# A change to a kernel

A Trainium2 kernel in raw Bass. Each change is traced through the code before it is run; then its result is given, and at the end why.

## The inputs

From the reference program:

~~~python
D_MODEL = 1024
BATCH = 1
SEQ = 256
DEPTH = 2
DEC_BATCH = 8
DEC_SEQ = 4
PAST_LEN = 2048
PAGE_SIZE = 128
A_WIDTH = D_MODEL
A_GROUPS = 8
A_GROUP_DIM = A_WIDTH // A_GROUPS
A_CHUNK = 128
R_HEADS = 4
R_QK_DIM = D_MODEL // R_HEADS
R_V_DIM = 2 * R_QK_DIM
R_QK_WIDTH = R_HEADS * R_QK_DIM
R_V_WIDTH = R_HEADS * R_V_DIM
R_CHUNK = 128
ROPE_BASE = 10000.0
IN_COLS = 2 * A_WIDTH + 2 * R_QK_WIDTH + 2 * R_V_WIDTH + 2 * D_MODEL
N_GROUPS = 4
EXPERTS_PER_GROUP = 8
N_EXPERTS = N_GROUPS * EXPERTS_PER_GROUP
TOP_K = 2
EXPERT_DIM = 256
EPS = 1e-6
kernel_name = "hybrid_gmlp_retention_hmoe_decode_step"
_drawn_inputs = setup_inputs
def setup_inputs(seed: int = 0) -> dict:
    key = jax.random.key(seed)
    ks = jax.random.split(key, 24)
    nrm = jax.random.normal
    D = D_MODEL
    f32 = jnp.float32
    return {
        "x_prompt": nrm(ks[0], (BATCH, SEQ, D), f32),
        "x_sample": nrm(ks[1], (DEC_BATCH, DEC_SEQ, D), f32),
        "state_ret": 0.05 * nrm(ks[2], (DEPTH, DEC_BATCH, R_HEADS, R_QK_DIM, R_V_DIM), f32),
        "c_prompt": nrm(ks[3], (BATCH, D), f32),
        "c_sample": nrm(ks[4], (DEC_BATCH, D), f32),
        "w_mod": 0.5 * D ** -0.5 * nrm(ks[5], (DEPTH, D, 6 * D), f32),
        "b_mod": 0.02 * nrm(ks[6], (DEPTH, 6 * D), f32),
        "norm1_g": 1.0 + 0.02 * nrm(ks[7], (DEPTH, D), f32),
        "w_in": D ** -0.5 * nrm(ks[8], (DEPTH, D, IN_COLS), f32),
        "ln_v_g": 1.0 + 0.02 * nrm(ks[9], (DEPTH, A_WIDTH), f32),
        "ln_v_b": 0.02 * nrm(ks[10], (DEPTH, A_WIDTH), f32),
        "w_s": A_CHUNK ** -0.5 * nrm(ks[11], (DEPTH, A_GROUPS, A_CHUNK, A_CHUNK), f32),
        "b_s": 1.0 + 0.02 * nrm(ks[12], (DEPTH, A_GROUPS, A_CHUNK), f32),
        "w_a_out": A_WIDTH ** -0.5 * nrm(ks[13], (DEPTH, A_WIDTH, D), f32),
        "w_b_out": R_V_WIDTH ** -0.5 * nrm(ks[14], (DEPTH, R_V_WIDTH, D), f32),
        "w_o": D ** -0.5 * nrm(ks[15], (DEPTH, D, D), f32),
        "norm2_g": 1.0 + 0.02 * nrm(ks[16], (DEPTH, D), f32),
        "w_router_group": D ** -0.5 * nrm(ks[17], (DEPTH, D, N_GROUPS), f32),
        "b_router_group": 0.01 * nrm(ks[18], (DEPTH, N_GROUPS), f32),
        "w_router_expert": D ** -0.5 * nrm(ks[19], (DEPTH, D, N_EXPERTS), f32),
        "b_router_expert": 0.01 * nrm(ks[20], (DEPTH, N_EXPERTS), f32),
        "w_gate": D ** -0.5 * nrm(ks[21], (DEPTH, N_EXPERTS, D, EXPERT_DIM), f32),
        "w_up": D ** -0.5 * nrm(ks[22], (DEPTH, N_EXPERTS, D, EXPERT_DIM), f32),
        "w_down": EXPERT_DIM ** -0.5 * nrm(ks[23], (DEPTH, N_EXPERTS, EXPERT_DIM, D), f32),
        "final_g": 1.0 + 0.02 * nrm(jax.random.fold_in(key, 99), (D,), f32),
    }
def setup_inputs(seed=0):
    import zlib
    import numpy as np
    out = dict(_drawn_inputs(seed))
    spreads = {}
    factors = {'ln_v_g': 2.761,
     'ln_v_b': 2.86,
     'b_s': 7.474,
     'norm2_g': 3.329,
     'b_router_group': 8.0,
     'b_router_expert': 6.963,
     'final_g': 2.856}
    for name, (base, spread) in spreads.items():
        noise = np.random.default_rng([zlib.crc32(name.encode()), seed]).standard_normal(out[name].shape)
        drawn = base * np.exp(spread * noise) if base else spread * noise
        out[name] = __import__('jax').numpy.asarray(drawn.astype(out[name].dtype))
    for name, factor in factors.items():
        out[name] = (out[name] * factor).astype(out[name].dtype)
    return out
~~~

## The kernel

This version passes the check below. Parts that the changes do not touch are left out, as marked.

~~~python
import math
from contextlib import ExitStack
import numpy as np
import concourse.bass as bass
from concourse import mybir
D = 1024
SEQ = 256
DEPTH = 2
NB, NT = 8, 4
NS = NB * NT
TOK = SEQ + NS
PAST = 2048
# ... lines 13 to 53 left out
    for n, step in enumerate(columns):
# ... lines 55 to 72 left out
STEPS = [layer_steps(l) for l in range(DEPTH)]
# ... lines 74 to 86 left out
SEVEN_TILES = ["m1", "m3", "c11", "m5", "m6", "m7", "m4"]
def seven(step):
    kind, i = step
    return kind in SEVEN_KINDS or kind in ("v", "b") and i >= 1
SEVEN_AT = {s: n for n, s in enumerate((l, s) for l in range(DEPTH) for s in STEPS[l] if seven(s))}
BENT_AT = {s: n for n, s in enumerate((l, s) for l in range(DEPTH) for s in STEPS[l] if seven(s) and s[0] in ("v", "u", "ga", "gr"))}
def tiles_of(step, l):
    kind, i = step
    if seven(step):
# ... lines 96 to 134 left out
for _l in range(DEPTH):
    if _l == 0:
        use((0, "ss1"), YBANK)
    for _s in STEPS[_l]:
# ... lines 139 to 142 left out
        for _t in tiles_of(_s, _l):
            if _t == "c11":
# ... lines 145 to 195 left out
    l, step = key
# ... lines 197 to 290 left out
def build(nc, stream, consts, params, x_in, c_in, gfin, y_out, state_out, state_sample_out, v_out):
    f32, i32 = mybir.dt.float32, mybir.dt.int32
    ALU, ACT, AX = mybir.AluOpType, mybir.ActivationFunctionType, mybir.AxisListType
    with ExitStack() as ctx:
        def sb(name, shape, dt=f32):
            return ctx.enter_context(nc.sbuf_tensor(name, shape, dt))
        def sem(name):
            return ctx.enter_context(nc.semaphore(name))
# ... lines 299 to 397 left out
        pt = X(2, TOK)
        rows4 = X(4, TOK)
        hid = X(4, 64)
        hidT = X(2 * P)
        yslot = X(D)
        first_xs = cut(yslot, KT, P)
        part = X(TOK)
        diag = cut(prm[:, bs_at:bs_at + 3 * 4 * P], 3 * 4, P)
        over_hid = cut(ovd[:, 2 * D:2 * D + 4 * 64], 4, 64)
        xs.append(W(place[0], KT, P))
        prod, ein, e2, oh8, oh8b = X(3, NE), X(3, 8), X(3, 8), X(3, 8), X(3, 8)
        g4, g4b, eg, col = X(3, 4), X(3, 4), X(3, 4), X(16, 3)
        oh12, cnt, slots, picked = X(2, 3, NE), X(3, NE), X(3, NE), X(3, NE)
        oh1, oh2 = oh12[:, 0, :, :], oh12[:, 1, :, :]
        diff, nbb, nn = X(NE), X(P), X(P)
        otf, obe, rowoff, vals, packed = X(4, NOVER), X(3, NE), X(NE), X(3, 4), X(2, 3)
        lgs = X(3, P)
        assert place[0] <= WORK
        slot_loaded = [sem(f"slot_loaded{r}") for r in range(RING)]
        rest_of_slot = [sem(f"rest_of_slot{r}") for r in range(RING)]
        half_read = sem("half_read")
        state_stored = [sem(f"state_stored{r}") for r in range(RING)]
        acc_ready = [sem(f"acc_ready{b}") for b in range(8)]
        acc_free = [sem(f"acc_free{b}") for b in range(8)]
        c_loaded = sem("c_loaded")
        x_loaded = sem("x_loaded")
        head_loaded = sem("head_loaded")
        rest_loaded = sem("rest_loaded")
        params_loaded = [sem(f"params_loaded{l}") for l in range(DEPTH)]
        head_next = sem("head_next")
        setup_done = sem("setup_done")
        silu_c_ready = sem("silu_c_ready")
        square_ready = sem("square_ready")
        sum_ready = sem("sum_ready")
        scale_ready = sem("scale_ready")
        scaled_ready = sem("scaled_ready")
        affine_ready = sem("affine_ready")
        samples_ready = sem("samples_ready")
        var_ready = sem("var_ready")
        rstd_ready = sem("rstd_ready")
        ln_ready = sem("ln_ready")
# ... lines 439 to 444 stand in the diff
        merged_ready = sem("merged_ready")
        mask_ready = sem("mask_ready")
        qm_zero = sem("qm_zero")
        qm_ready = sem("qm_ready")
        kzm_ready = sem("kzm_ready")
        rf_stored = sem("rf_stored")
        b_ready = sem("b_ready")
        x_ready = sem("x_ready")
        exp_in = sem("exp_in")
        exp_out = sem("exp_out")
        counts_ready = sem("counts_ready")
        offsets_ready = sem("offsets_ready")
        xs_ready = sem("xs_ready")
        over_xs_ready = sem("over_xs_ready")
        tables_ready = sem("tables_ready")
        sel_ready = sem("sel_ready")
        pt_ready = sem("pt_ready")
        silu_ready = sem("silu_ready")
        over_gu_loaded = sem("over_gu_loaded")
        over_down_loaded = sem("over_down_loaded")
        over_gu_made = sem("over_gu_made")
        over_hidden = sem("over_hidden")
        over_down_made = sem("over_down_made")
        over_sum_made = sem("over_sum_made")
        over_sum_taken = sem("over_sum_taken")
        y_ready = sem("y_ready")
        y_stored = sem("y_stored")
        def bank(key):
            return TILES[key][0]
        def wait_reads(eng, keys, free=None):
            least = {}
            for key in keys:
                b, u = TILES[key]
                least[b] = max(least.get(b, 0), u + 1)
            if free is not None:
                b, u = TILES[free]
                least[b] = max(least.get(b, 0), u)
            for b, value in least.items():
                if value > 0:
                    eng.wait_ge(acc_free[b], value)
        def wait_free(pe, key, reads=()):
            wait_reads(pe, reads, free=key)
            return ps[bank(key)]
        def wait_made(eng, key):
            b, u = TILES[key]
            eng.wait_ge(acc_ready[b], u + 1)
            return ps[b]
# ... lines 492 to 500 left out
        def part_of(w, kh, nh):
            half, cols = w.shape[1] // 2, w.shape[2] // 2
            return w[:, kh * half:(kh + 1) * half, nh * cols:(nh + 1) * cols]
        def weights_of(l, step):
            k_tiles = 2 * KT if step[0] == "b" else KT
            return cut(ring[LOAD_AT[l, step] % RING][:, :], k_tiles, SLOT // k_tiles)
# ... lines 507 to 550 left out
                elif HALVED[n] and HALVED[n - RING] and before[1][2] < 2:
                    sp.wait_ge(half_read, before[0] * PAIRS + before[1][1] + 1)
                else:
                    wait_made(sp, LAST_TILE[before])
                if HALVED[n]:
                    load_half(n, 0)
                    if HALVED[n - RING] and before[1][2] < 2:
                        wait_made(sp, LAST_TILE[before])
                    load_half(n, 1)
                else:
                    load(n)
            for half in range(4):
                sp.wait_ge(y_ready, 2 * half + 2)
                sp.dma_start(y_out[:, 2 * half:2 * half + 2, :], hT[:, 2 * half:2 * half + 2, :]).then_inc(y_stored, 16)
            sp.wait_ge(y_stored, 64)
            sp.wait_ge(rf_stored, 16 * HEADS * DEPTH)
        @block.gpsimd
        def _(pool):
            pool.memset(ones[:, :], 1.0).then_inc(setup_done, 1)
            pool.memset(novf[:, :], 0.0).then_inc(setup_done, 1)
            pool.wait_ge(rest_loaded, 32)
            def inverse_root(l, n):
                pool.wait_ge(var_ready, l * VARS + n + 1)
                if n >= 5:
                    pool.wait_ge(b_ready, l * B_DONE + n - 4)
                m = n % 2
                pool.tensor_tensor(rstd[:, m:m + 1], moments[:, m, 1:2], C("eps"), ALU.add)
                pool.drain()
                pool.tensor_tensor(rstd[:, m:m + 1], rstd[:, m:m + 1], C("half"), ALU.pow).then_inc(rstd_ready, 1)
            for l in range(DEPTH):
                if l > 0:
                    pool.wait_ge(x_ready, (norm_of(l, 1) - 1) * KT + 1)
                    pool.dma_start(prm[:, PFIRST:PW], params[l, :, PFIRST:PW]).then_inc(params_loaded[l], 16)
                pool.wait_ge(params_loaded[l], 16)
                wss = cut(R("wss"), 2, NS)
                mask = C("mixmask").rearrange("p (o t) -> p o t", o=1).broadcast_to([P, 2, NS])
                pool.tensor_tensor(wss, wss, mask, ALU.mult).then_inc(mask_ready, 1)
                wst = cut(R("wst"), 8, P)
                pool.affine_select(out=wst, in_=wst, compare_op=ALU.is_ge, fill=0.0, base=0,
                                   pattern=[[0, 8], [1, P]], channel_multiplier=-1).then_inc(mask_ready, 1)
# ... lines 591 to 596 stand in the diff
                        n_var = 2
                    elif step == ("lnfold", 1):
                        inverse_root(l, n_var)
                        n_var += 1
                        pool.wait_ge(ln_ready, l * LN_DONE + LN_DONE)
                        pool.dma_start(row(v_out, l), work[:, VV_AT + 2 * D:VV_AT + 2 * D + 2 * P]).then_inc(v_stored, 16)
                        pool.memset(prm[:, ln_at:ln_at + 2 * D], 0.0).then_inc(qm_zero, 1)
                    elif kind == "st":
                        if i == 0:
                            wait_reads(pool, [(l, ("kts", 0), "t")])
                        for b in range(2) if i == 0 else range(i + 1, min(i + 2, NB)):
                            if b >= 2:
                                wait_made(pool, (l, ("st", b - 2), f"1{HEADS - 1}"))
                            pool.tensor_tensor(kzm[:, b % 2, :], kzs[:, :], C("zetas")[:, b:b + 1].broadcast_to([P, DK]), ALU.mult).then_inc(kzm_ready, 1)
                    elif kind == "r1":
                        inverse_root(l, n_var)
                        n_var += 1
                    elif kind == "y":
                        inverse_root(l, n_var)
                        n_var += 1
                    elif kind == "ysum":
                        inverse_root(l, n_var)
                        n_var += 1
                    elif kind == "o":
                        for f in range(max(1, 4 * i), min(4 * i + 4, KT - 1)):
                            pool.wait_ge(square_ready, norm_of(l, 2) * KT + f + 1)
                            if f > 1:
                                pool.drain()
                            pool.tensor_tensor(square[2][:, 0, :], square[2][:, 0, :], square[2][:, f, :], ALU.add).then_inc(sum_ready, 1)
                assert n_var == VARS
                pool.wait_ge(tables_ready, l + 1)
                if l + 1 < DEPTH:
                    pool.dma_start(prm[:, 0:PFIRST], params[l + 1, :, 0:PFIRST]).then_inc(head_next, 16)
                first = pool.value_load(novi[0:1, 0:1], min_val=0, max_val=DEPTH * NOVER)
                number = pool.value_load(novi[0:1, 1:2], min_val=0, max_val=NOVER)
                with pool.If(number > 0):
                    wait_made(pool, (l, ("pair", 0), f"g{KT // 2 - 1}"))
                    with pool.Fori(0, number) as n:
                        o = first + n
                        gu = pool.value_load(otab[0:1, 0, bass.ds(n, 1)], min_val=0, max_val=LAYER_SLOTS - 1)
# ... lines 637 to 648 left out
        def _(pe):
# ... lines 650 to 669 left out
                w = cut(slot(l, step)[:, :], k_tiles, cols * P)
                for c in range(cols):
                    out = wait_free(pe, (l, step, f"c{c}"), reads if c == 0 else ())
                    for k in range(k_tiles):
                        last = mm(out[:, 0:TOK], w[:, k, c * P:c * P + P], act[:, k, :], k == 0, k == k_tiles - 1)
                    made(last, (l, step, f"c{c}"))
            def token_major(l, step):
                w = cut(slot(l, step)[:, :], KT, 512)
                m = norm_of(l, 1)
                for tt in range(2):
                    out = wait_free(pe, (l, step, f"p{tt}"))
                    for k in range(KT):
                        if step == ("v", 0) and tt == 0:
                            pe.wait_ge(affine_ready, m * KT + k + 1)
                        last = mm(out[:, :], hT[:, k, tt * P:tt * P + P], w[:, k, :], k == 0, k == KT - 1)
                    made(last, (l, step, f"p{tt}"))
                out = wait_free(pe, (l, step, "s"))
                if step == ("v", 0):
                    pe.wait_ge(samples_ready, m + 1)
                for k in range(KT):
                    for j in range(4):
                        last = mm(out[32 * j:32 * j + 32, 0:P], hT[:, k, SAMPLES], w[:, k, j * P:j * P + P],
                                  k == 0, k == KT - 1, skip_group_check=True)
                made(last, (l, step, "s"))
            def token_seven(l, step):
                w = cut(slot(l, step)[:, :], KT, 512)
                n = SEVEN_AT[l, step]
                s1, s4, s2, s3 = sums_h
                out = wait_free(pe, (l, step, "s"))
                for k in range(KT):
                    for j in range(4):
                        last = mm(out[32 * j:32 * j + 32, 0:P], hT[:, k, SAMPLES], w[:, k, j * P:j * P + P],
                                  k == 0, k == KT - 1, skip_group_check=True)
                made(last, (l, step, "s"))
                def product(name, tokens, kh, nh, fresh=True):
                    part = part_of(w, kh, nh)
                    out = wait_free(pe, (l, step, name))
                    for k in range(KT // 2):
                        last = mm(out[:, 0:2 * P], tokens[:, k, 0:P], part[:, k, :], fresh and k == 0, k == KT // 2 - 1, skip_group_check=True)
                    made(last, (l, step, name))
                product("m1", hT[:, 0:KT // 2, RIGHT], 0, 0)
# ... lines 711 to 723 stand in the diff
                slot(l, step)
                n, half = SEVEN_AT[l, step], w.shape[1] // 2
                s1, s4, s2, s3 = sums
                def product(name, tokens, kh, nh, fresh=True):
                    part = part_of(w, kh, nh)
                    wait_free(pe, (l, step, name))
                    out, width = out_of(l, step, name), tokens.shape[2]
                    for c in range(part.shape[2] // P):
                        for k in range(half):
                            last = mm(out[:, c, 0:width], part[:, k, c * P:c * P + P], tokens[:, k, :],
                                      fresh and c == 0 and k == 0, k == half - 1, skip_group_check=True)
                    made(last, (l, step, name))
                product("m1", act[:, 0:half, RIGHT], 0, 0)
# ... lines 737 to 749 stand in the diff
                    return
                l, step = pending.pop()
                key = (l, step, "modt")
                out = wait_free(pe, key, [(l, step, "modp")])
                buf = modp[:, MOD_TURN[step[1]] % 2, :]
                for c in range(4):
                    last = transposed(out[:, c * P:c * P + P], buf[:, c * P:c * P + P], C("ident"))
                made(last, key)
            def mod_product(l, step):
                w = cut(slot(l, step)[:, :], KT, 512)
                out = wait_free(pe, (l, step, "modp"))
                for half in range(2):
                    for j in range(4):
                        last = mm(out[32 * j:32 * j + 32, :], cT[:, 2 * j + half, :], w[:, 2 * j + half, :],
                                  half == 0, half == 1, skip_group_check=True)
                made(last, (l, step, "modp"))
                fold_pending()
                pending.append((l, step))
            def gather(keys, four, cols, at):
                for k in range(4 * four, 4 * four + 4):
                    out = wait_free(pe, keys[k % 4]) if at == 0 else ps[bank(keys[k % 4])]
                    for tt in range(2):
                        mm(out[:, at:at + cols.stop - cols.start], htok[:, tt, k * P:k * P + P], psel[:, tt, cols], tt == 0, False, skip_group_check=True)
                for k in range(4 * four, 4 * four + 4):
                    rows = slice(32 * (k % 4), 32 * (k % 4) + 32)
                    out = ps[bank(keys[k % 4])][:, at:at + cols.stop - cols.start]
                    last = mm(out, htok[rows, 2, four * P:four * P + P], psel[rows, 2, cols], False, True, skip_group_check=True)
                    if at + 2 * (cols.stop - cols.start) > 512:
                        made(last, keys[k % 4])
            def scatter(l, p, fts):
                for ft in fts:
                    key = (l, ("pair", p), f"c{ft}")
                    out = wait_free(pe, key)
                    made(mm(out[:, 0:TOK], yslot[:, ft * P:ft * P + P], pt[:, p % 2, :], True, True), key)
            def to_tiles(ap, n):
                return ap.rearrange("p (o e) -> p o e", o=1).broadcast_to([ap.shape[0], n, NE])
            pe.wait_ge(setup_done, 2)
            for l in range(DEPTH):
                for step in STEPS[l]:
                    kind, i = step
# ... lines 790 to 877 left out
                    elif kind == "r1":
                        values = vr[:, 0, i * DV:i * DV + DV]
                        out = wait_free(pe, (l, step, "y0"), [(l, ("sc", i), "t")] + [(l, ("vr", n), t) for n in range(4) for t in ("c11", "m3", "m5", "m4")])
# ... lines 881 to 1072 left out
        def _(act):
# ... lines 1074 to 1088 left out
            def first_partial(l, step):
                key, n = (l, step, "m1"), SEVEN_AT[l, step]
                wait_made(act, key)
                if n > 0:
                    before = list(SEVEN_AT)[n - 1]
                    wait_reads(act, [(*before, "m7")])
                taken(apply(partial(step)[0], out_of(l, step, "m1"), ACT.Copy), key)
            def bend(l, step, parts, func):
                c11, c12, c22, c21 = parts
                wait_made(act, (l, step, "c11"))
                taken(apply(c11, out_of(l, step, "c11"), func), (l, step, "c11"))
# ... lines 1100 to 1131 left out
            for l in range(DEPTH):
                n_var = 3
                for step in STEPS[l]:
# ... lines 1135 to 1176 left out
                    elif kind == "vr":
# ... lines 1178 to 1182 left out
                        wait_made(act, (l, step, "c11"))
                        taken(apply(parts_of(step)[0], out_of(l, step, "c11"), ACT.Copy), (l, step, "c11"))
# ... lines 1185 to 1314 left out
        def _(dve):
            def settle():
                dve.drain()
# ... lines 1318 to 1324 left out
            def layer_norm(rows, n, l, gain, offset):
                dve.wait_ge(rstd_ready, l * VARS + n + 1)
                m = n % 2
                dve.tensor_scalar(rows, rows, moments[:, m, 0:1], rstd[:, m:m + 1], ALU.subtract, ALU.mult)
# ... lines 1329 to 1345 left out
                parts = wait_made(dve, key)[:, :].rearrange("p (c j r) -> p c r j", c=4, j=4)[:, :, 0:ROWS, :]
                taken(dve.tensor_reduce(dst, parts, op=ALU.add, axis=AX.X), key)
                settle()
                dve.tensor_tensor(dst, dst, bias, ALU.add)
                settle()
            def scale(l, n):
                at, gain = (KT, "g1") if n == 1 else (4 * KT, "g2")
                gains = R(gain).rearrange("p (k o) -> p k o", o=1).broadcast_to([P, KT, ROWS])
                dve.scalar_tensor_tensor(scaled[:, :, :], mod_of(l)[:, at:at + KT, :], 1.0, gains, ALU.add, ALU.mult).then_inc(scale_ready, 1)
                settle()
            def invert(key):
                wait_reads(dve, [key])
                dve.reciprocal(rms, rms)
                settle()
            def samples(l, n, part):
                shift = 0 if n == 1 else 3 * KT
                hs = by_sequence(hT[:, :, :])
                if part == 0:
                    each = rms[:, SAMPLES].rearrange("p (o t) -> p o t", o=1).broadcast_to([P, KT, NS])
                    dve.tensor_tensor(hT[:, :, SAMPLES], xT[:, :, SAMPLES], each, ALU.mult)
                elif part == 1:
                    dve.tensor_tensor(hs, hs, of_rows(scaled[:, :, :]), ALU.mult)
                else:
                    dve.tensor_tensor(hs, hs, of_rows(mod_of(l)[:, shift:shift + KT, :]), ALU.add).then_inc(samples_ready, 1)
            def prompt(k):
                dve.tensor_tensor(hT[:, k, 0:SEQ], xT[:, k, 0:SEQ], rms[:, 0:SEQ], ALU.mult).then_inc(scaled_ready, 1)
            def token_sums(act, sums):
                half = act.shape[1] // 2
                s1, s4, s2, s3 = sums
                a11, a12, a21, a22 = act[:, 0:half, RIGHT], act[:, half:2 * half, RIGHT], act[:, 0:half, LEFT], act[:, half:2 * half, LEFT]
                settle()
                dve.tensor_tensor(s1[:, :, 0:P], a21, a22, ALU.add)
                dve.tensor_tensor(s3, a11[:, :, 0:P], a21, ALU.subtract)
                dve.tensor_copy(s1[:, :, P:RIDE], a11[:, :, P:RIDE])
                dve.tensor_copy(s4[:, :, P:RIDE], a12[:, :, P:RIDE])
                settle()
                dve.tensor_tensor(s2, s1[:, :, 0:P], a11[:, :, 0:P], ALU.subtract)
                settle()
                dve.tensor_tensor(s4[:, :, 0:P], a12[:, :, 0:P], s2, ALU.subtract).then_inc(sums_ready, 1)
            def turn_weights(l, step):
# ... lines 1386 to 1402 stand in the diff
                wait_made(dve, (l, step, "m6"))
                taken(dve.tensor_tensor(first[:, :, 0:P], first[:, :, 0:P], out_of(l, step, "m6")[:, :, 0:P], ALU.add), (l, step, "m6"))
                settle()
                wait_made(dve, (l, step, "m5"))
                dve.tensor_tensor(upper, first, out_of(l, step, "m5"), ALU.add)
                wait_made(dve, (l, step, "m7"))
                taken(dve.tensor_tensor(lower, first[:, :, 0:P], out_of(l, step, "m7")[:, :, 0:P], ALU.add), (l, step, "m7"))
                settle()
                taken(dve.tensor_tensor(c12, upper, out_of(l, step, "m3"), ALU.add), (l, step, "m3"))
                taken(dve.tensor_tensor(c22, lower, out_of(l, step, "m5")[:, :, 0:P], ALU.add), (l, step, "m5"))
                wait_made(dve, (l, step, "m4"))
                taken(dve.tensor_tensor(c21, lower, out_of(l, step, "m4")[:, :, 0:P], ALU.add), (l, step, "m4"))
            def rotate(dst, h, tokens, x):
                by_cos, by_sin = turned()
                width = x.shape[2]
                cos = C("cos")[:, tokens].rearrange("p (o t) -> p o t", o=1).broadcast_to([P, 2, width])
                sin = C("sin")[:, tokens].rearrange("p (o t) -> p o t", o=1).broadcast_to([P, 2, width])
                dve.tensor_tensor(by_cos[:, :, 0:width], x, cos, ALU.mult)
                last = dve.tensor_tensor(by_sin[:, :, 0:width], x, sin, ALU.mult)
                settle()
                dve.tensor_tensor(dst[:, 2 * h, tokens], by_cos[:, 0, 0:width], by_sin[:, 1, 0:width], ALU.subtract)
                dve.tensor_tensor(dst[:, 2 * h + 1, tokens], by_sin[:, 0, 0:width], by_cos[:, 1, 0:width], ALU.add)
                settle()
                return last
            def gated_add(out, gate, f, key, n):
                dve.scalar_tensor_tensor(xT[:, f, 0:SEQ], out[:, 0:SEQ], gate[:, f, 0:1], xT[:, f, 0:SEQ], ALU.mult, ALU.add)
                part_s = rope[:, 0, f % 2 * NS:f % 2 * NS + NS]
                taken(dve.tensor_tensor(cut(part_s, NB, NT), cut(out[:, SAMPLES], NB, NT), of_rows(gate[:, f:f + 1, :])[:, 0, :, :], ALU.mult), key)
                settle()
                dve.tensor_tensor(xT[:, f, SAMPLES], xT[:, f, SAMPLES], part_s, ALU.add).then_inc(x_ready, 1)
            def build_sel(l):
                for cols in (slice(0, HEAD), slice(HEAD, PACK)):
                    for tt in range(3):
                        dve.tensor_scalar(psel[:, tt, cols], C("iota")[:, cols], packed[:, 0, tt:tt + 1], None, ALU.is_equal)
                    settle()
                    for tt in range(3):
                        sel = psel[:, tt, cols]
                        last = dve.scalar_tensor_tensor(sel, C("iota")[:, cols], packed[:, 1, tt:tt + 1], sel, ALU.is_equal, ALU.add)
                    last.then_inc(sel_ready, 1)
            def build_pt(buf):
                dve.scalar_tensor_tensor(part, rows4[:, 0, :], slotcol[:, :], rows4[:, 2, :], ALU.is_equal, ALU.mult)
# ... lines 1444 to 1472 left out
            def choose(l):
# ... lines 1474 to 1477 left out
                dve.tensor_tensor(g4, groups, spread(best, GROUPS), ALU.subtract).then_inc(exp_in, 1)
# ... lines 1479 to 1498 left out
                dve.tensor_tensor(delta, m2, m1, ALU.subtract).then_inc(exp_in, 1)
# ... lines 1500 to 1533 left out
            def offsets(l):
# ... lines 1535 to 1539 left out
                dve.tensor_tensor(slots, prod, over_tokens(obe[:, 0, :]), ALU.subtract)
# ... lines 1541 to 1544 left out
                dve.tensor_tensor(diff, diff, C("base32"), ALU.subtract)
# ... lines 1546 to 1592 left out
            for l in range(DEPTH):
                n_var = 3
                for step in STEPS[l]:
# ... lines 1596 to 1657 left out
                        settle()
                        wait_reads(dve, [(l, ("v", s), "s") for s in range(2)])
                        dve.bn_stats(stats[:, 0, :], work[:, VV_AT + 2 * D:VV_AT + 2 * D + 2 * P])
                        settle()
                        dve.bn_aggr(moments[:, 2, :], stats[:, 0:1, :]).then_inc(fold_ready, 1)
                        for tt in range(2):
                            layer_norm(vn[:, tt, :], tt, l, R("lng"), R("lnb"))
                    elif step == ("lnfold", 0):
                        out = wait_made(dve, (l, step, "t"))
                        taken(dve.tensor_copy(moments[:, 0, :], out[:, 0:2]), (l, step, "t"))
                        settle()
                        dve.tensor_tensor(moments[:, 3, 0:1], moments[:, 2, 0:1], moments[:, 0, 0:1], ALU.subtract)
                        settle()
                        dve.tensor_tensor(moments[:, 3, 1:2], moments[:, 3, 0:1], moments[:, 3, 0:1], ALU.mult).then_inc(fold_ready, 1)
                    elif step == ("lnfold", 1):
                        out = wait_made(dve, (l, step, "t"))
                        taken(dve.tensor_copy(moments[:, 3, :], out[:, 0:2]), (l, step, "t"))
                        settle()
                        dve.tensor_tensor(moments[:, 0, 1:2], moments[:, 0, 1:2], moments[:, 3, 1:2], ALU.add).then_inc(var_ready, 1)
                        layer_norm(work[:, VV_AT + 2 * D:VV_AT + 2 * D + 2 * P], 2, l, R("lngs"), R("lnbs"))
                    elif kind == "mix":
                        if i == 0:
                            dve.wait_ge(bent, BENT_AT[l, ("u", 1)] + 1)
                        c, g = i // 2, 4 * (i % 2)
                        out = wait_made(dve, (l, step, "t"))
                        dve.tensor_tensor(mixed, out[:, :], R("bs")[:, g * P:g * P + 512], ALU.add)
                        settle()
                        us = uT[:, g:g + 4, c * P:c * P + P]
                        taken(dve.tensor_tensor(us, us, cut(mixed, 4, P), ALU.mult), (l, step, "t"))
                        settle()
                    elif kind == "mixs":
                        out = wait_made(dve, (l, step, "t"))
                        pair = cut(mixed[:, 0:2 * NS], 2, NS)
                        bias = R("bss").rearrange("p (s j t) -> p s j t", s=2, j=4)[:, :, i, :]
                        dve.tensor_tensor(pair, cut(out[:, 0:2 * NS], 2, NS), bias, ALU.add)
                        settle()
                        us = uT.rearrange("p (s j) t -> p s j t", s=2)[:, :, i, SAMPLES]
                        taken(dve.tensor_tensor(us, us, pair, ALU.mult), (l, step, "t"))
                        settle()
                    elif kind == "a":
                        turn_weights(l, step)
                        gates, sums = parts_of(step), quarters(step)
                        if i == 0:
                            dve.wait_ge(bent, BENT_AT[l, ("ga", 1)] + 1)
                        taken(dve.tensor_tensor(gates[0], gates[0], out_of(l, step, "c11"), ALU.mult), (l, step, "c11"))
                        join(l, step, *sums)
                        settle()
                        for n in range(3):
                            dve.tensor_tensor(gates[1 + n], gates[1 + n], sums[n], ALU.mult)
                    elif kind in ("q", "k"):
                        dst = qT if kind == "q" else kT
                        turn_weights(l, step)
                        taken(rotate(dst, 2 * i, RIGHT, out_of(l, step, "c11")), (l, step, "c11"))
                        c12, c22, c21 = quarters(step)
                        join(l, step, c12, c22, c21)
                        settle()
                        rotate(dst, 2 * i + 1, RIGHT, c12)
                        rotate(dst, 2 * i + 1, LEFT, c22)
                        rotate(dst, 2 * i, LEFT, c21)
                        dve.nop().then_inc(turned_ready, 1)
                    elif kind == "scs":
                        dve.wait_ge(qm_zero, l + 1)
                        xis = C("xis").rearrange("p (m b t) -> p m b t", m=KT, b=NB)
                        for b in range(NB):
                            last = dve.tensor_tensor(qm[:, b, :, NT * b:NT * b + NT], qT[:, :, SEQ + NT * b:SEQ + NT * b + NT], xis[:, :, b, :], ALU.mult)
                        last.then_inc(qm_ready, 1)
                        out = wait_made(dve, (l, step, "t"))
                        each = out[:, 0:NS].rearrange("p (o t) -> p o t", o=1).broadcast_to([P, HEADS, NS])
                        taken(dve.tensor_tensor(cut(scs[:, :], HEADS, NS), each, cut(C("masks"), HEADS, NS), ALU.mult), (l, step, "t"))
                    elif kind == "sc":
                        out = wait_made(dve, (l, step, "t"))
                        mask = C("decay")[:, 2 * i * P:2 * i * P + 2 * P]
                        dve.tensor_tensor(scT[:, 0:2, :], cut(out[:, 0:2 * P], 2, P), cut(mask, 2, P), ALU.mult)
                        taken(dve.tensor_tensor(scT[:, 2, :], out[:, 2 * P:3 * P], mask[:, 0:P], ALU.mult), (l, step, "t"))
                    elif kind in ("r1", "y"):
                        c = 0 if kind == "r1" else 1
                        key = (l, step, f"y{c}")
                        settle()
                        out = wait_made(dve, key)
                        moments_of([out[:, :]], n_var, l)
                        settle()
                        rows = sg[:, c, i * DV:i * DV + DV]
                        if step == ("r1", 0):
                            dve.wait_ge(bent, BENT_AT[l, ("gr", 3)] + 1)
                        taken(dve.scalar_tensor_tensor(rows, out[:, :], moments[:, n_var % 2, 0:1], rows, ALU.subtract, ALU.mult), key)
                        n_var += 1
                    elif kind == "st":
                        state = cut(ring[LOAD_AT[l, step] % RING][:, :], HEADS, 2, DV)
                        for dt in range(2):
                            for h in range(HEADS):
                                key = (l, step, f"{dt}{h}")
                                out = wait_made(dve, key)
                                taken(dve.scalar_tensor_tensor(state[:, h, dt, :], state[:, h, dt, :], math.exp(decay(h) * NT), out[:, :], ALU.mult, ALU.add), key)
                    elif kind == "ysum":
                        settle()
                        out = wait_made(dve, (l, "ysample"))
                        moments_of([out[:, :]], n_var, l)
                        settle()
                        wait_reads(dve, [(l, ("gr", n), "s") for n in range(4)])
                        taken(dve.scalar_tensor_tensor(sgs, out[:, :], moments[:, n_var % 2, 0:1], sgs, ALU.subtract, ALU.mult), (l, "ysample"))
                        n_var += 1
                    elif kind == "bt" and i % 2 == 1:
                        out = wait_made(dve, (l, step, "t"))
                        tt, q = i // 4, i % 4
                        taken(dve.tensor_copy(bT[:, 4 * q:4 * q + 4, tt * P:tt * P + P], cut(out[:, :], 4, P)), (l, step, "t"))
                    elif step == ("b", 0):
                        wait_reads(dve, [(l, ("bts", 0), "t")] + [(l, ("bt", n), "t") for n in range(8)])
                        token_sums(bT, sums_b)
                        for c in range(2):
                            if c == 0:
                                wait_reads(dve, [(l, ("gb", s), f"c{cc}") for s in range(2) for cc in range(4)])
                            out = wait_made(dve, (l, step, f"c{c}"))
                            dve.tensor_tensor(rope[:, c, :], out[:, 0:TOK], sgb[:, c, :], ALU.mult)
                            settle()
                            taken(dve.tensor_tensor(merged[:, c, :], merged[:, c, :], rope[:, c, :], ALU.add), (l, step, f"c{c}"))
                    elif kind == "b":
                        turn_weights(l, step)
                        f = 2 * i
                        sums, gated = quarters(step), parts_of(step)
                        taken(dve.tensor_tensor(rope[:, 0:1, RIGHT], sgb[:, f:f + 1, RIGHT], out_of(l, step, "c11"), ALU.mult), (l, step, "c11"))
                        join(l, step, *sums)
                        settle()
                        dve.tensor_tensor(rope[:, 1:2, RIGHT], sgb[:, f + 1:f + 2, RIGHT], sums[0], ALU.mult)
                        dve.tensor_tensor(rope[:, 1:2, LEFT], sgb[:, f + 1:f + 2, LEFT], sums[1], ALU.mult)
                        dve.tensor_tensor(rope[:, 0:1, LEFT], sgb[:, f:f + 1, LEFT], sums[2], ALU.mult)
                        settle()
                        last = dve.tensor_tensor(merged[:, f:f + 2, :], merged[:, f:f + 2, :], rope[:, :, :], ALU.add)
                        if i == 3:
                            last.then_inc(merged_ready, 1)
                    elif kind == "o":
                        for c in range(4):
                            key = (l, step, f"c{c}")
                            gated_add(wait_made(dve, key), mod_of(l)[:, 2 * KT:3 * KT, :], 4 * i + c, key, norm_of(l, 2))
                    elif kind == "logits":
                        choose(l)
                    elif kind == "place":
                        places(l)
                    elif kind == "offsets":
                        offsets(l)
                assert n_var == VARS
                gate = mod_of(l)[:, 5 * KT:6 * KT, :]
                for p in range(PAIRS):
                    pair = ("pair", p)
                    out = wait_made(dve, (l, pair, "gu"))
                    dve.wait_ge(silu_ready, l * PAIRS + p + 1)
                    up = cut(out[:, :], 4, 2, 64)[:, :, 1, :]
                    taken(dve.tensor_tensor(hid[:, :, :], hid[:, :, :], up, ALU.mult), (l, pair, "gu"))
                    if p == 0:
                        wait_reads(dve, tiles(l, pair, ("bc0", "bc1", "bc2")))
                        first = dve.value_load(novi[0:1, 0:1], min_val=0, max_val=DEPTH * NOVER)
                        number = dve.value_load(novi[0:1, 1:2], min_val=0, max_val=NOVER)
                        with dve.If(number > 0):
                            dve.tensor_scalar(slotcol[:, :], slotcol[:, :], float(NE * CAP), None, ALU.add)
                            settle()
                            with dve.Fori(0, number) as n:
                                o = first + n
                                dve.wait_ge(over_hidden, o * TURNS + 2)
                                up = cut(ps[2][:, :], 4, 2, 64)[:, :, 1, :]
                                dve.tensor_tensor(over_hid, over_hid, up, ALU.mult).then_inc(over_hidden, 1)
                                build_pt(0)
                                settle()
                                dve.wait_ge(over_down_made, o + 2)
# ... lines 1820 to 1953 left out
~~~

## The check

Each version is built for the chip and then run in the instruction-level simulator with its race detector on. The run must end, and the outputs must be finite and agree with the reference within bounds. A version can fail by a data race, a semaphore race, a deadlock, NaN or inf, wrong values, a read of memory that it has not written, or a refusal by the build. The simulator fills memory that was never written with NaN and refuses most reads of bytes that still belong to an earlier tile.

## Change 1, to the kernel above

~~~diff
--- before.py
+++ after.py
@@ -439,6 +439,7 @@
         fold_ready = sem("fold_ready")
         v_stored = sem("v_stored")
         weights_ready = sem("weights_ready")
+        weights_late = sem("weights_late")
         sums_ready = sem("sums_ready")
         bent = sem("bent")
         turned_ready = sem("turned_ready")
@@ -591,6 +592,12 @@
                 n_var = 0
                 for step in STEPS[l]:
                     kind, i = step
+                    if seven(step):
+                        w, n = weights_of(l, step), SEVEN_AT[l, step]
+                        pool.wait_ge(weights_ready, 2 * n + 2)
+                        pool.tensor_tensor(part_of(w, 0, 0), part_of(w, 1, 1), part_of(w, 0, 0), ALU.subtract).then_inc(weights_late, 1)
+                        wait_made(pool, (l, step, "c11"))
+                        pool.tensor_tensor(part_of(w, 1, 0), part_of(w, 1, 0), part_of(w, 1, 1), ALU.subtract).then_inc(weights_late, 1)
                     if step == ("v", 1):
                         inverse_root(l, 0)
                         inverse_root(l, 1)
@@ -711,13 +718,13 @@
                 pe.wait_ge(sums_ready, 3 * l + 1)
                 product("m3", s4, 1, 1)
                 product("c11", hT[:, KT // 2:KT, RIGHT], 1, 0, False)
-                pe.wait_ge(weights_ready, 4 * n + 1)
+                pe.wait_ge(weights_ready, 2 * n + 1)
                 product("m5", s1, 0, 1)
-                pe.wait_ge(weights_ready, 4 * n + 2)
+                pe.wait_ge(weights_ready, 2 * n + 2)
                 product("m6", s2, 1, 1)
-                pe.wait_ge(weights_ready, 4 * n + 3)
+                pe.wait_ge(weights_late, 2 * n + 1)
                 product("m7", s3, 0, 0)
-                pe.wait_ge(weights_ready, 4 * n + 4)
+                pe.wait_ge(weights_late, 2 * n + 2)
                 product("m4", hT[:, KT // 2:KT, LEFT], 1, 0)
             def feature_seven(l, step, act, sums, sums_n):
                 w = weights_of(l, step)
@@ -737,13 +744,13 @@
                 pe.wait_ge(sums_ready, 3 * l + sums_n)
                 product("m3", s4, 1, 1)
                 product("c11", act[:, half:2 * half, RIGHT], 1, 0, False)
-                pe.wait_ge(weights_ready, 4 * n + 1)
+                pe.wait_ge(weights_ready, 2 * n + 1)
                 product("m5", s1, 0, 1)
-                pe.wait_ge(weights_ready, 4 * n + 2)
+                pe.wait_ge(weights_ready, 2 * n + 2)
                 product("m6", s2, 1, 1)
-                pe.wait_ge(weights_ready, 4 * n + 3)
+                pe.wait_ge(weights_late, 2 * n + 1)
                 product("m7", s3, 0, 0)
-                pe.wait_ge(weights_ready, 4 * n + 4)
+                pe.wait_ge(weights_late, 2 * n + 2)
                 product("m4", act[:, half:2 * half, LEFT], 1, 0)
             def fold_pending(group=None):
                 if not pending or group is not None and FOLD_OF[pending[0][1][1]][0:2] != group:
@@ -1386,17 +1393,13 @@
                 n = LOAD_AT[l, step]
                 dve.wait_ge(slot_loaded[n % RING], 16 * (n // RING + 1))
                 w = weights_of(l, step)
-                b11, b12, b21, b22 = part_of(w, 0, 0), part_of(w, 0, 1), part_of(w, 1, 0), part_of(w, 1, 1)
+                b11, b12, b22 = part_of(w, 0, 0), part_of(w, 0, 1), part_of(w, 1, 1)
                 if step[0] in ("v", "vr", "gr"):
                     wait_made(dve, (l, step, "s"))
                 dve.tensor_tensor(b12, b12, b11, ALU.subtract).then_inc(weights_ready, 1)
                 settle()
                 wait_made(dve, (l, step, "m3"))
                 dve.tensor_tensor(b22, b22, b12, ALU.subtract).then_inc(weights_ready, 1)
-                settle()
-                dve.tensor_tensor(b11, b22, b11, ALU.subtract).then_inc(weights_ready, 1)
-                wait_made(dve, (l, step, "c11"))
-                dve.tensor_tensor(b21, b21, b22, ALU.subtract).then_inc(weights_ready, 1)
             def join(l, step, c12, c22, c21):
                 first, upper, lower = partial(step)
                 wait_reads(dve, [(l, step, "m1")])
~~~

### Trace

1. The hunks, in order.
   - Semaphores: `weights_late` is created beside `weights_ready`.
   - GpSimd step loop: for every seven step, the pool waits `weights_ready >= 2n+2` and writes quarter (0,0) as (1,1) minus (0,0). It then waits for tile `c11` and writes quarter (1,0) as (1,0) minus (1,1). Each write increments `weights_late` by one.
   - `token_seven`: `m5` and `m6` wait `weights_ready` 2n+1 and 2n+2. `m7` and `m4` wait `weights_late` 2n+1 and 2n+2.
   - `feature_seven`: the same four waits.
   - `turn_weights` on VectorE: the last two subtractions go. With them go one `settle()` and `wait_made(dve, (l, step, "c11"))`. The name `b21` goes.

2. Counts. For n = 0 VectorE brings `weights_ready` to 1 and 2, and PE waits 1 and 2. For n = 1 it reaches 3 and 4, and PE waits 3 and 4. For n = 10 the values are 21 and 22. For the last step N-1 they are 2N-1 and 2N. The pool raises `weights_late` to the same numbers. Each semaphore has one incrementing engine. Any use of `weights_ready` in left-out lines cannot be checked. In the printed lines every wait is renumbered.

3. Does the pool overwrite quarter (0,0) while it is still read? Its readers are `m1` on PE and the first VectorE subtraction. VectorE runs `settle()` and `wait_made(dve, (l, step, "m3"))` before the `b22` write. `m3` follows `m1` on PE, and matmuls complete in program order. `weights_ready` at 2n+2 therefore implies that both readers have finished. For v, vr and gr the "s" product is also covered by `wait_made(dve, (l, step, "s"))`. That wait closes this access.

4. Quarter (1,0). `c11` reads it as `product("c11", ..., 1, 0, False)`. The pool's `wait_made(pool, (l, step, "c11"))` stands before the write. The other operand, (1,1), is read by `m6` at the same time, and these two reads of SBUF do not conflict. The second pool instruction reads nothing that the first wrote, and writes nothing that the first reads or writes, so no wait is needed between the Q7 cores.

5. Could SP reload the ring slot under the pool? `m7` waits for the first pool write and `m4` for the second. The printed reload waits `wait_made(sp, LAST_TILE[before])`. The construction of `LAST_TILE` is left out, but `SEVEN_TILES` ends in `m4`. With `m4` made, both pool instructions are complete.

6. Operand legality. Both pool operations touch only SBUF views of `ring`, all with the same partitions. The semaphore wait on an `acc_ready` value is not a PSUM access. GpSimd supports `tensor_tensor`. A VectorE operation with two SBUF inputs can block it on the shared port, which costs only time.

7. Can the pool's new waits close a cycle? The pool walks `STEPS` in the same order as the other engines. At ("v", 1) it first waits for VectorE's two subtractions and for `c11`, and only then runs `inverse_root(l, 0)`. Does VectorE need `rstd_ready` before those subtractions? The printed `layer_norm(vn...)` stands after the statistics, which need the finished v values. At r1 and y, `inverse_root` waits `b_ready` for values two variables back. No cycle shows in the printed lines. Parts of the ACT and PE loops are left out.

8. The removed `settle()` stood between the `b22` write and a VectorE read of `b22`. VectorE no longer reads `b22` at all, so nothing relied on that drain for the weights.

9. The removed `wait_made(dve, (l, step, "c11"))` also stood ahead of whatever VectorE does after `turn_weights`. Who else on VectorE reads `c11`?
   - Kinds q and k: `turn_weights(l, step)` and directly after it `taken(rotate(dst, 2 * i, RIGHT, out_of(l, step, "c11")), (l, step, "c11"))`.
   - Kind a: `gates[0], gates[0], out_of(l, step, "c11"), ALU.mult`.
   - Kind b with i >= 1: `rope[:, 0:1, RIGHT], sgb[...], out_of(l, step, "c11"), ALU.mult`.
   None of the three has its own `wait_made` for `c11`. By contrast, ACT has one in `bend` and one in the vr branch.

10. Does another line supply the order? `out_of(l, step, name)` takes no engine. PE calls it after its own `wait_free`, and `bend` calls it after `wait_made(act, ...)`, so it is used as a view. `parts_of(step)`, `quarters(step)` and `turned()` also take no engine and are used as views, though their bodies are left out. For a at i = 0 there is `dve.wait_ge(bent, BENT_AT[l, ("ga", 1)] + 1)`, which concerns an earlier step. `join` waits for `m1` reads and `m6`, but it is called after the `c11` read in all three branches.

11. Run by hand for a q step with index n. PE issues `m1`, then `m3`, then `c11` onto quarter (1,0), with `fresh` False so that it accumulates on `m1`'s partial product. It then waits `weights_ready >= 2n+1` for `m5`. VectorE writes `b12`, settles, waits until `m3` is made, and writes `b22`. Its last known PE point is `m3`, and all of `c11`'s matmuls come after that point. `rotate` then reads `c11`'s PSUM region with nothing that orders it after those matmuls. In the old code the wait before the `b21` subtraction gave exactly this order. The pool now holds that wait, and VectorE waits on nothing the pool increments here.

12. Consequences at that place. A PE write and a VectorE read of one bank are unordered. The Trainium skill's PSUM page says such simultaneous access raises a collision and returns wrong data. `taken` can also release `c11`'s bank on `acc_free` before PE has made the tile. The bank already holds `m1`'s partial product, so never-written memory is not what the read meets. Wrong values might follow where the subtraction ends before `c11` does, but the missing order exists on every schedule.

13. Weighing. The weight quarters, counts and slot reuse close by the waits in steps 2 to 5. The lost `c11` wait on VectorE does not close for q, k, a or b. A race detector should meet it at the first such step in layer 0, before any output comparison. A deadlock has no support in the printed lines. The forecast is a data race on the `c11` PSUM tile between PE and VectorE.

Verdict before the run: it fails with a data race (chance of passing: 3 in 100).

### Result

The version failed with a data race.

~~~text
PsumBankConflict: PSUM bank conflict (core 0): DVE READ(ps3) and the earlier Activation READ(ps3) both use PSUM bank 3, partitions 0-31, and nothing orders them: the earlier instruction is Activation instruction #53 and engine DVE is only synchronized with Activation instructions through #52.
Prior Instruction I-8653 : ACT Activation wait:S[acc_free1]>=8 out=[dt.float32@work_set:[[16128, 128], [1, 320]]] in=[dt.float32@ps3_set:[[512, 128], [1, 320]], 0, 1, 0] func=ActivationFunctionType.Copy  update:S[acc_free3]++1
Current Instruction I-11063 : DVE TensorTensor wait:S[bent]>=5 out=[dt.float32@work_set+4736:[[16128, 128], [288, 2], [1, 160]]] in=[dt.float32@work_set+4736:[[16128, 128], [288, 2], [1, 160]], dt.float32@ps3_set:[[512, 128], [1, 320]]] op=AluOpType.mult  update:S[acc_free3]++1
~~~

## Trying a fix

Steps 9 to 12 found the missing `c11` wait. The message shows it at kind a, i = 0: DVE's multiply with `bent` >= 5 reads ps3, unordered after Activation #53, likely `first_partial`'s copy of `m1`. PE's wait before `c11` covers that copy; DVE no longer inherits it.

~~~diff
--- before.py
+++ after.py
@@ -1401,4 +1401,5 @@
                 wait_made(dve, (l, step, "m3"))
                 dve.tensor_tensor(b22, b22, b12, ALU.subtract).then_inc(weights_ready, 1)
+                wait_made(dve, (l, step, "c11"))
             def join(l, step, c12, c22, c21):
                 first, upper, lower = partial(step)
~~~

At the end of `turn_weights` the wait orders kinds a, q, k and b after `c11`, and through PE's `wait_free` after the Activation copy. PE reaches `c11` without any weight increment of that step, so the wait closes no cycle by itself. Both subtractions stay on the pool and no count changes. The remaining risk is a second fault from the pool's new waits against left-out lines, which the first stop may have hidden. Chance of passing: 88 in 100.

The patched version passed the check.

The run confirms that `wait_made(dve, (l, step, "c11"))` in `turn_weights` cures the missing order; the patched version was not run on a chip. The pool keeps both subtractions, and only the removed wait returns. That PE's wait covers ACT's copy rests on the left-out `TILES`. By the printed lines the wait could also stand at the reads in "a", "q"/"k" and "b". No run tested the reads of each kind alone.

## Why change 1 failed

Accesses of two engines to one PSUM bank in one 32-partition quadrant have to be ordered, reads included. The message states it for the simulator, and the Trainium skill's PSUM page says that colliding ScalarE and VectorE reads mostly return wrong data. Before the change, the wait ahead of the `b21` subtraction protected these lines. On a chip an overlap could therefore give wrong data, and DVE could also read before PE finishes `c11` (not run).

The trace in hindsight. The forecast of a data race was right. Step 9 decided it: the removed wait also guarded the VectorE reads of `c11` in "a", "q"/"k" and "b". Step 13 missed the reported pair in "on the `c11` PSUM tile between PE and VectorE": that pair is an ACT read and a DVE read of one bank, the ACT one likely of `m1`. Steps 11 and 12 followed only the PE order and missed that `c11`'s wait likely also carried ACT's read.

Step 8 is false in "VectorE no longer reads `b22` at all": the kept subtraction `dve.tensor_tensor(b22, b22, b12, ALU.subtract)` reads it. Only the reads of the new `b22` are gone, so the step's conclusion about the drain stands.

The counts in step 2 hold, 21 and 22 for n = 10 included. The pass of the patched version supports, in the simulator, the pool's order and the absence of a cycle in step 7, which rested partly on left-out loops. It also supports step 5, which rested on the left-out `LAST_TILE`.

To carry over. When work and its wait move to another engine, list every later access on the old engine, read or write, that the wait covered. Include other engines' earlier accesses to the same bytes or PSUM bank that it ordered indirectly.
